# Rescheduling of the output-projection weight splits and output tiles beside attention, with their low parts moved from Pool subtraction to the accumulating DMA

A Trainium2 kernel in raw Bass, reviewed for correctness before it was run.

## The reference

~~~python
import jax, jax.numpy as jnp
from jax import lax
import numpy as np
import math
D_MODEL = 1024
BATCH = 1
SEQ = 512
DEPTH = 2
N_META = 16
D_MIX = D_MODEL
D_CONV = D_MIX // 2
CONV_WIDTH = 31
N_HEADS = 8
HEAD_DIM = 64
D_ATTN = N_HEADS * HEAD_DIM
N_IDX_HEADS = 8
IDX_DIM = 64
TOPK_MAX = 256
ROPE_THETA = 10000.0
Q_BLOCK = 64
POS_BLOCK = 128
LN_EPS = 1e-5
IDX_SCALE = IDX_DIM ** -0.5
IDX_W_SCALE = N_IDX_HEADS ** -0.5
DEEPNORM_ALPHA = (2.0 * DEPTH) ** 0.25
DEEPNORM_BETA = (8.0 * DEPTH) ** -0.25
IN_SIZES = [D_CONV, D_CONV, D_CONV, D_ATTN, D_ATTN, D_ATTN, D_ATTN,
            N_IDX_HEADS * IDX_DIM, IDX_DIM, N_IDX_HEADS]
D_IN = sum(IN_SIZES)
IN_SPLITS = [sum(IN_SIZES[:i + 1]) for i in range(len(IN_SIZES) - 1)]
def layer_norm(x, g, b):
    xf = x.astype(jnp.float32)
    mu = jnp.mean(xf, axis=-1, keepdims=True)
    var = jnp.mean(jnp.square(xf - mu), axis=-1, keepdims=True)
    y = (xf - mu) * lax.rsqrt(var + LN_EPS) * g.astype(jnp.float32) + b.astype(jnp.float32)
    return y.astype(x.dtype)
def rope_tables(length, dim):
    inv_freq = ROPE_THETA ** (-jnp.arange(0, dim, 2, dtype=jnp.float32) / dim)
    ang = jnp.arange(length, dtype=jnp.float32)[:, None] * inv_freq[None, :]
    return jnp.cos(ang), jnp.sin(ang)
def apply_rope(x, cos, sin):
    half = x.shape[-1] // 2
    x1, x2 = x[..., :half], x[..., half:]
    out = jnp.concatenate([x1 * cos - x2 * sin, x2 * cos + x1 * sin], axis=-1)
    return out.astype(x.dtype)
def conformer_conv_branch(a, g, z, w_dw, b_dw, ln_g, ln_b):
    u = a * jax.nn.sigmoid(g)
    u = lax.conv_general_dilated(
        u, w_dw[:, None, :].astype(u.dtype), window_strides=(1,),
        padding=[(CONV_WIDTH - 1, 0)],
        dimension_numbers=('NWC', 'WIO', 'NWC'),
        feature_group_count=D_CONV) + b_dw
    u = jax.nn.silu(layer_norm(u, ln_g, ln_b))
    return u * jax.nn.silu(z)
def dsa_sparse_attention(q, k, v, qi, ki, wi, topk):
    B, L = q.shape[0], q.shape[1]
    nb = L // Q_BLOCK
    key_pos = jnp.arange(L)
    ki32 = ki.astype(jnp.float32)
    def to_blocks(t):
        return jnp.moveaxis(t.reshape((B, nb, Q_BLOCK) + t.shape[2:]), 1, 0)
    def one_block(args):
        qb, qib, wib, start = args
        q_pos = start + jnp.arange(Q_BLOCK)
        causal = key_pos[None, :] <= q_pos[:, None]
        logits = jnp.einsum('bqhd,bsd->bqhs', qib.astype(jnp.float32), ki32) * IDX_SCALE
        score = jnp.einsum('bqhs,bqh->bqs', jax.nn.relu(logits),
                           wib.astype(jnp.float32) * IDX_W_SCALE)
        score = jnp.where(causal[None], score, -jnp.inf)
        _, idx = lax.top_k(score, topk)
        valid = idx <= q_pos[None, :, None]
        kg = jax.vmap(lambda kk, ii: kk[ii])(k, idx)
        vg = jax.vmap(lambda vv, ii: vv[ii])(v, idx)
        s = jnp.einsum('bqhd,bqkhd->bqhk', qb, kg).astype(jnp.float32) * (HEAD_DIM ** -0.5)
        s = jnp.where(valid[:, :, None, :], s, -jnp.inf)
        p = jax.nn.softmax(s, axis=-1).astype(v.dtype)
        return jnp.einsum('bqhk,bqkhd->bqhd', p, vg)
    starts = jnp.arange(nb) * Q_BLOCK
    out = lax.map(one_block, (to_blocks(q), to_blocks(qi), to_blocks(wi), starts))
    return jnp.moveaxis(out, 0, 1).reshape(B, L, D_ATTN)
def first_inputs(seed: int = 0) -> dict:
    key = jax.random.key(seed)
    ks = jax.random.split(key, 10)
    f32 = jnp.float32
    x = jax.random.normal(ks[0], (BATCH, SEQ, D_MODEL), f32)
    meta_tokens = jax.random.normal(ks[1], (N_META, D_MODEL), f32)
    w_in = jax.random.normal(ks[2], (DEPTH, D_MODEL, D_IN), f32) * D_MODEL ** -0.5
    conv_w = jax.random.normal(ks[3], (DEPTH, CONV_WIDTH, D_CONV), f32) * CONV_WIDTH ** -0.5
    conv_b = 0.01 * jax.random.normal(ks[4], (DEPTH, D_CONV), f32)
    conv_ln_g = 1.0 + 0.01 * jax.random.normal(ks[5], (DEPTH, D_CONV), f32)
    conv_ln_b = 0.01 * jax.random.normal(ks[6], (DEPTH, D_CONV), f32)
    w_out = jax.random.normal(ks[7], (DEPTH, D_MIX, D_MODEL), f32) * (D_MIX ** -0.5) * DEEPNORM_BETA
    post_ln_g = 1.0 + 0.01 * jax.random.normal(ks[8], (DEPTH, D_MODEL), f32)
    post_ln_b = 0.01 * jax.random.normal(ks[9], (DEPTH, D_MODEL), f32)
    return {"x": x, "meta_tokens": meta_tokens, "w_in": w_in, "conv_w": conv_w,
            "conv_b": conv_b, "conv_ln_g": conv_ln_g, "conv_ln_b": conv_ln_b,
            "w_out": w_out, "post_ln_g": post_ln_g, "post_ln_b": post_ln_b}
def first_block(x, meta_tokens, w_in, conv_w, conv_b, conv_ln_g, conv_ln_b, w_out,
              post_ln_g, post_ln_b):
    B, S, D = x.shape
    L = S + N_META
    topk = min(TOPK_MAX, L // 4)
    Lp = -(-L // POS_BLOCK) * POS_BLOCK
    meta = jnp.broadcast_to(meta_tokens[None].astype(x.dtype), (B, N_META, D))
    h = jnp.concatenate([meta, x, jnp.zeros((B, Lp - L, D), x.dtype)], axis=1)
    cos, sin = rope_tables(Lp, HEAD_DIM)
    cos_h, sin_h = cos[:, None, :], sin[:, None, :]
    for l in range(DEPTH):
        proj = jnp.einsum('bld,de->ble', h, w_in[l])
        a, g, zc, q, k, v, za, qi, ki, wi = jnp.split(proj, IN_SPLITS, axis=-1)
        y_conv = conformer_conv_branch(a, g, zc, conv_w[l], conv_b[l], conv_ln_g[l], conv_ln_b[l])
        q = apply_rope(q.reshape(B, Lp, N_HEADS, HEAD_DIM), cos_h, sin_h)
        k = apply_rope(k.reshape(B, Lp, N_HEADS, HEAD_DIM), cos_h, sin_h)
        v = v.reshape(B, Lp, N_HEADS, HEAD_DIM)
        qi = apply_rope(qi.reshape(B, Lp, N_IDX_HEADS, IDX_DIM), cos_h, sin_h)
        ki = apply_rope(ki, cos, sin)
        y_attn = dsa_sparse_attention(q, k, v, qi, ki, wi, topk) * jax.nn.silu(za)
        y = jnp.einsum('ble,ed->bld', jnp.concatenate([y_conv, y_attn], axis=-1), w_out[l])
        h = layer_norm(DEEPNORM_ALPHA * h + y, post_ln_g[l], post_ln_b[l])
    return h[:, N_META:L]
DEPTH_2 = 1
GRID_W = 64
N_Q_HEADS = 8
N_KV_HEADS = 2
GQA_GROUP = N_Q_HEADS // N_KV_HEADS
ATTN_WIDTH = N_Q_HEADS * HEAD_DIM
KV_WIDTH = N_KV_HEADS * HEAD_DIM
Q_BLOCK_2 = 128
AXIAL_DIM = HEAD_DIM // 2
CHUNK = 128
N_GROUPS = 8
GMLP_WIDTH = 512
GROUP_DIM = GMLP_WIDTH // N_GROUPS
N_BRANCHES = 2
EPS = 1e-6
IN_SIZES_2 = (ATTN_WIDTH, KV_WIDTH, KV_WIDTH, ATTN_WIDTH,
            GMLP_WIDTH, GMLP_WIDTH, GMLP_WIDTH, N_BRANCHES * D_MODEL)
IN_WIDTH = sum(IN_SIZES_2)
IN_SPLITS_2 = tuple(int(s) for s in np.cumsum(IN_SIZES_2)[:-1])
def rmsnorm(x, gain):
    x32 = x.astype(jnp.float32)
    y = x32 * lax.rsqrt(jnp.mean(x32 * x32, axis=-1, keepdims=True) + EPS)
    return (y * gain.astype(jnp.float32)).astype(x.dtype)
def layernorm(x, gain, bias):
    x32 = x.astype(jnp.float32)
    mu = jnp.mean(x32, axis=-1, keepdims=True)
    var = jnp.mean(jnp.square(x32 - mu), axis=-1, keepdims=True)
    y = (x32 - mu) * lax.rsqrt(var + EPS)
    return (y * gain.astype(jnp.float32) + bias.astype(jnp.float32)).astype(x.dtype)
def rope_half(x, ang):
    n = x.shape[-1] // 2
    x1, x2 = x[..., :n], x[..., n:]
    cos, sin = jnp.cos(ang).astype(x.dtype), jnp.sin(ang).astype(x.dtype)
    return jnp.concatenate([x1 * cos - x2 * sin, x1 * sin + x2 * cos], axis=-1)
def axial_rope(x, row_ang, col_ang):
    return jnp.concatenate([rope_half(x[..., :AXIAL_DIM], row_ang),
                            rope_half(x[..., AXIAL_DIM:], col_ang)], axis=-1)
def block_attention(q, k, v):
    B, S = q.shape[0], q.shape[1]
    n_blk = S // Q_BLOCK_2
    scale = 1.0 / math.sqrt(HEAD_DIM)
    qb = q.reshape(B, n_blk, Q_BLOCK_2, N_KV_HEADS, GQA_GROUP, HEAD_DIM).transpose(1, 0, 3, 4, 2, 5)
    kt = k.transpose(0, 2, 1, 3)
    vt = v.transpose(0, 2, 1, 3)
    def one_block(q_blk):
        s = jnp.einsum('bhgqd,bhkd->bhgqk', q_blk, kt).astype(jnp.float32) * scale
        p = jax.nn.softmax(s, axis=-1).astype(vt.dtype)
        return jnp.einsum('bhgqk,bhkd->bhgqd', p, vt)
    o = lax.map(one_block, qb)
    return o.transpose(1, 0, 4, 2, 3, 5).reshape(B, S, ATTN_WIDTH)
def hybrid_layer(x, norm_gain, w_in, q_gain, k_gain, w_proj_attn,
                 ln_v_gain, ln_v_bias, w_spatial, b_spatial, w_proj_gmlp,
                 b_merge, w_out):
    B, S, _ = x.shape
    rows = S // GRID_W
    h = rmsnorm(x, norm_gain)
    z = jnp.einsum('bsd,de->bse', h, w_in)
    q, k, v, gate_a, u_in, v_in, gate_b, g_merge = jnp.split(z, IN_SPLITS_2, axis=-1)
    row_idx = jnp.repeat(jnp.arange(rows, dtype=jnp.float32), GRID_W)
    col_idx = jnp.tile(jnp.arange(GRID_W, dtype=jnp.float32), rows)
    inv_freq = ROPE_THETA ** (-jnp.arange(0, AXIAL_DIM, 2, dtype=jnp.float32) / AXIAL_DIM)
    row_ang = (row_idx[:, None] * inv_freq)[:, None, :]
    col_ang = (col_idx[:, None] * inv_freq)[:, None, :]
    q = axial_rope(rmsnorm(q.reshape(B, S, N_Q_HEADS, HEAD_DIM), q_gain), row_ang, col_ang)
    k = axial_rope(rmsnorm(k.reshape(B, S, N_KV_HEADS, HEAD_DIM), k_gain), row_ang, col_ang)
    v = v.reshape(B, S, N_KV_HEADS, HEAD_DIM)
    attn = block_attention(q, k, v) * jax.nn.silu(gate_a)
    y_a = jnp.einsum('bse,ed->bsd', attn, w_proj_attn)
    u = jax.nn.gelu(u_in)
    vv = layernorm(jax.nn.gelu(v_in), ln_v_gain, ln_v_bias)
    vv = vv.reshape(B, S // CHUNK, CHUNK, N_GROUPS, GROUP_DIM)
    v_mix = jnp.einsum('gij,bcjgd->bcigd', w_spatial, vv) + b_spatial.T[:, :, None]
    gm = u * v_mix.reshape(B, S, GMLP_WIDTH) * jax.nn.silu(gate_b)
    y_b = jnp.einsum('bse,ed->bsd', gm, w_proj_gmlp)
    g = jax.nn.sigmoid(g_merge.reshape(B, S, N_BRANCHES, D_MODEL) + b_merge)
    y = g[:, :, 0, :] * y_a + g[:, :, 1, :] * y_b
    return x + jnp.einsum('bsd,de->bse', y, w_out)
def second_inputs(seed: int = 0) -> dict:
    key = jax.random.key(seed)
    ks = jax.random.split(key, 16)
    L = DEPTH_2
    nrm = lambda k, shape, fan: jax.random.normal(k, shape, jnp.float32) * (fan ** -0.5)
    return {
        "x": jax.random.normal(ks[0], (BATCH, SEQ, D_MODEL), jnp.float32),
        "norm_gain": 1.0 + 0.05 * jax.random.normal(ks[1], (L, D_MODEL), jnp.float32),
        "w_in": nrm(ks[2], (L, D_MODEL, IN_WIDTH), D_MODEL),
        "q_gain": 1.0 + 0.05 * jax.random.normal(ks[3], (L, HEAD_DIM), jnp.float32),
        "k_gain": 1.0 + 0.05 * jax.random.normal(ks[4], (L, HEAD_DIM), jnp.float32),
        "w_proj_attn": nrm(ks[5], (L, ATTN_WIDTH, D_MODEL), ATTN_WIDTH),
        "ln_v_gain": 1.0 + 0.05 * jax.random.normal(ks[6], (L, GMLP_WIDTH), jnp.float32),
        "ln_v_bias": 0.02 * jax.random.normal(ks[7], (L, GMLP_WIDTH), jnp.float32),
        "w_spatial": nrm(ks[8], (L, N_GROUPS, CHUNK, CHUNK), CHUNK),
        "b_spatial": 1.0 + 0.05 * jax.random.normal(ks[9], (L, N_GROUPS, CHUNK), jnp.float32),
        "w_proj_gmlp": nrm(ks[10], (L, GMLP_WIDTH, D_MODEL), GMLP_WIDTH),
        "b_merge": 0.02 * jax.random.normal(ks[11], (L, N_BRANCHES, D_MODEL), jnp.float32),
        "w_out": nrm(ks[12], (L, D_MODEL, D_MODEL), D_MODEL),
        "final_gain": 1.0 + 0.05 * jax.random.normal(ks[13], (D_MODEL,), jnp.float32),
    }
def second_block(x, norm_gain, w_in, q_gain, k_gain, w_proj_attn, ln_v_gain, ln_v_bias,
              w_spatial, b_spatial, w_proj_gmlp, b_merge, w_out, final_gain):
    for l in range(DEPTH_2):
        x = hybrid_layer(x, norm_gain[l], w_in[l], q_gain[l], k_gain[l], w_proj_attn[l],
                         ln_v_gain[l], ln_v_bias[l], w_spatial[l], b_spatial[l],
                         w_proj_gmlp[l], b_merge[l], w_out[l])
    return rmsnorm(x, final_gain)
def setup_inputs(seed=0):
    out = dict(first_inputs(seed))
    for name, value in second_inputs(seed + 1).items():
        if name != "x":
            out[name + "_2"] = value
    return out
def reference(
    x, meta_tokens, w_in, conv_w, conv_b, conv_ln_g, conv_ln_b, w_out, post_ln_g, post_ln_b,
    norm_gain_2, w_in_2, q_gain_2, k_gain_2, w_proj_attn_2, ln_v_gain_2, ln_v_bias_2,
    w_spatial_2, b_spatial_2, w_proj_gmlp_2, b_merge_2, w_out_2, final_gain_2,
):
    x = first_block(
        x, meta_tokens, w_in, conv_w, conv_b, conv_ln_g, conv_ln_b, w_out, post_ln_g, post_ln_b,
    )
    return second_block(
        x, norm_gain_2, w_in_2, q_gain_2, k_gain_2, w_proj_attn_2, ln_v_gain_2, ln_v_bias_2,
        w_spatial_2, b_spatial_2, w_proj_gmlp_2, b_merge_2, w_out_2, final_gain_2,
    )
_drawn_inputs = setup_inputs
def setup_inputs(seed=0):
    import zlib
    import numpy as np
    out = dict(_drawn_inputs(seed))
    spreads = {}
    factors = {'conv_b': 8.0,
     'conv_ln_g': 8.0,
     'conv_ln_b': 8.0,
     'post_ln_g': 3.804,
     'post_ln_b': 3.414,
     'q_gain_2': 22.035,
     'k_gain_2': 8.0,
     'ln_v_gain_2': 23.06,
     'ln_v_bias_2': 57.509,
     'b_spatial_2': 22.08,
     'b_merge_2': 8.0}
    for name, (base, spread) in spreads.items():
        noise = np.random.default_rng([zlib.crc32(name.encode()), seed]).standard_normal(out[name].shape)
        drawn = base * np.exp(spread * noise) if base else spread * noise
        out[name] = __import__('jax').numpy.asarray(drawn.astype(out[name].dtype))
    for name, factor in factors.items():
        out[name] = (out[name] * factor).astype(out[name].dtype)
    return out
~~~

## The kernel before

This version passed the check below.

Parts that the change does not touch are left out, as marked.

~~~python
from contextlib import ExitStack
import numpy as np
import concourse.bass as bass
from concourse import mybir
ALU = mybir.AluOpType
ACT = mybir.ActivationFunctionType
F32 = mybir.dt.float32
F32R = mybir.dt.float32r
BF16 = mybir.dt.bfloat16
P = 128
D = 1024
KD = D // P
SEQ = 512
META = 16
L = META + SEQ
PAD = 30
TAP_COUNT = PAD + 1
DC = 512
CT = DC // P
HEADS = 8
HD = 64
TOPK = 132
DEPTH = 2
ALPHA = (2.0 * DEPTH) ** 0.25
LN_EPS = 1e-5
EPS = 1e-6
SCALE = HD ** -0.5
IDX_SCALE = HD ** -0.5
IDX_W_SCALE = HEADS ** -0.5
THETA = 10000.0
GRID_W = 64
AXIAL = HD // 2
GROUPS = 8
GD = DC // GROUPS
START = [0, 16, 144, 272, 400]
SIZE = [16, 128, 128, 128, 128]
END = [s + n for s, n in zip(START, SIZE)]
TILES = range(5)
MAIN = range(1, 5)
REST = 64
SCORE_AT = [None, 0, 144, 416, 816]
SCORES = 816 + END[4]
MASK0_AT = SCORES
FILL = -3.0e38
MARK = -3.3e38
NO_MATCH = 3.3e38
HIDE = -1.0e30
BLOCK = 2048
RING = 4
BY_DVE = 2
FIRST_X = ((0, 1), (1, 2), (2, 4), (4, 6), (6, 8))
FIRST_W = ((0, 2), (2, 4), (4, 8))
FIRST_PIECES = (("x", 0), ("w", 0), ("x", 1), ("w", 1), ("x", 2), ("w", 2), ("x", 3), ("x", 4))
PASSES = ((0, 0), (0, 1), (1, 0))
def query_tiles(l):
    return TILES if l == 0 else MAIN
def column_halves(first):
    mid = first + (L - first) // 2
    return (first, mid), (mid, L)
WHOLE = 2
def gate_columns(l, part):
    first = META if l else 0
    return (first, L) if part == WHOLE else column_halves(first)[part]
def one_bank(l, name):
    return l == 2 or name == "qi" or (l == 1 and name == "q")
def weight_stream():
    blocks, uses = [], []
    def pairs(l, *names):
        for name in names:
            for c in (0, 2):
                blocks.append(((l, name, c), BLOCK, (l, name, c + 1)))
            uses.extend((l, name, c) for c in range(CT))
    def halves(l, name, tiles):
        for half in range(2):
            blocks.append(((l, name, half), BLOCK, (l, name, tiles[-1])))
        uses.extend((l, name, t) for t in tiles)
    def output(l, tiles):
        for n in range(2):
            for half in range(2):
                blocks.append(((l, "wo", n, half), BLOCK, (l, "wo", n, tiles[-1])))
            uses.extend((l, "wo", n, t) for t in tiles)
    def early_output(l, tiles):
        blocks.append(((l, "wo", 0, 0), BLOCK, (l, "wo", 0, 4, "conv")))
        blocks.append(((l, "wo", 1, 0), BLOCK, (l, "wo", 1, 4, "conv")))
        for n in range(2):
            blocks.append(((l, "wo", n, 1), BLOCK, (l, "wo", n, 4)))
        for n in range(2):
            uses.extend((l, "wo", n, t) for t in tiles if t < 4)
        uses.extend([(l, "wo", 0, 4, "conv"), (l, "wo", 1, 4, "conv"), (l, "wo", 0, 4), (l, "wo", 1, 4)])
    def conv_input(l, c):
        for name in ("a", "g"):
            blocks.append(((l, name, c), BLOCK, (l, name, c + 1)))
        if l == c == 0:
            uses.extend((l, name, cc) for name in ("a", "g") for cc in (c, c + 1))
        else:
            uses.extend((l, name, cc) for cc in (c, c + 1) for name in ("a", "g"))
    def gates_in_one_bank(l):
        blocks.append(((l, "za", 0), BLOCK, (l, "za", 1, WHOLE)))
        blocks.append(((l, "zc", 0), BLOCK, (l, "zc", 1, WHOLE)))
        blocks.append(((l, "za", 2), BLOCK, (l, "za", 3, 1)))
        blocks.append(((l, "zc", 2), BLOCK, (l, "zc", 3, 1)))
        uses.extend((l, name, c, WHOLE) for name in ("za", "zc") for c in (0, 1))
        uses.extend((l, name, c, half) for half in range(2) for name in ("za", "zc") for c in (2, 3))
    def gates(l, name):
        for c in (0, 2):
            blocks.append(((l, name, c), BLOCK, (l, name, c + 1, 1)))
        if name == "za":
            uses.extend((l, name, c + i, half) for c in (0, 2) for half in range(2) for i in range(2))
        else:
            uses.extend((l, name, c, half) for half in range(2) for c in range(CT))
    for l in range(DEPTH):
        conv_input(l, 0)
        pairs(l, "qi")
        blocks.append(((l, "ki", 0), KD * (HD + HEADS), (l, "ki", 0)))
        uses.append((l, "ki", 0))
        conv_input(l, 2)
        pairs(l, "q", "k")
        halves(l, "v", TILES)
        if l == 0:
            gates(l, "za")
            gates(l, "zc")
        else:
            gates_in_one_bank(l)
        early_output(l, query_tiles(l))
    l = DEPTH
    blocks.append(((l, "kv", 0), BLOCK, (l, "kv", 3)))
    for half in range(2):
        blocks.append(((l, "q", half), BLOCK, (l, "q", 3)))
    uses.extend((l, name, t) for name in ("kv", "q") for t in range(4))
    for name in ("vin", "u", "gb"):
        halves(l, name, range(4))
    pairs(l, "ga")
    for c in range(0, 2 * KD, 2):
        blocks.append(((l, "gm", c), BLOCK, (l, "gm", c + 1)))
        uses.extend([(l, "gm", c), (l, "gm", c + 1)])
    for d in (0, 4):
        for name in ("yb", "ya"):
            blocks.append(((l, name, d), BLOCK, (l, name, d + 3)))
        uses.extend((l, name, d + i) for i in range(4) for name in ("yb", "ya"))
    output(l, range(4))
    return blocks, uses
BLOCKS, USES = weight_stream()
NUMBER = {key: n for n, (key, _, _) in enumerate(BLOCKS)}
SPLIT_AT = {}
for _n in range(RING, len(BLOCKS)):
    _at = USES.index(BLOCKS[_n - RING][2]) + 1
    if USES[_at] in SPLIT_AT and USES[_at][1] != "wo":
        _at += 1
    SPLIT_AT.setdefault(USES[_at], []).append(_n)
V_CONVW = 0
V_CONVB = V_CONVW + DEPTH * TAP_COUNT * CT
V_CLNG = V_CONVB + DEPTH * CT
V_CLNB = V_CLNG + DEPTH * CT
V_BMERGE = V_CLNB + DEPTH * CT
V_BSPAT = V_BMERGE + 2 * KD
V_COUNT = V_BSPAT + GROUPS
def attention_items(l):
    return [(t, hd) for t in query_tiles(l) for hd in range(HEADS)]
BESIDE_INDEX = (("a", 2), ("g", 2), ("a", 3), ("g", 3))
INDEX_ORDER = (4, 3, 2, 1)
GATES_AHEAD = {0: (("za", 0, 0), ("za", 1, 0), ("za", 0, 1), ("za", 1, 1)),
               1: (("za", 0, WHOLE), ("za", 1, WHOLE))}
GATE_BANKS_AHEAD = {0: "ABCD", 1: "AB"}
GATE_ITEMS = {0: (0, 1, 2, 3, 4, 5, 6, 7, 8, 10, 12, 14), 1: (0, 2, 4, 5, 6, 7, 8, 10, 12, 14)}
GATE_BANKS = {0: "ABABABABAAAA", 1: "ABABABAAAA"}
GATES_AT = {
    0: (("za", 2, 0), ("za", 3, 0), ("za", 2, 1), ("za", 3, 1),
        ("zc", 0, 0), ("zc", 1, 0), ("zc", 2, 0), ("zc", 3, 0),
        ("zc", 0, 1), ("zc", 1, 1), ("zc", 2, 1), ("zc", 3, 1)),
    1: (("zc", 0, WHOLE), ("zc", 1, WHOLE), ("za", 2, 0), ("za", 3, 0), ("zc", 2, 0), ("zc", 3, 0),
        ("za", 2, 1), ("za", 3, 1), ("zc", 2, 1), ("zc", 3, 1)),
}
SPLIT_THIRD = {0: ("zc", 0), 1: ("za", 2)}
def gate_needed(l, name, t):
    return l, name, CT - 1, 0 if END[t] <= gate_columns(l, 0)[1] else 1
CONV_AT = {
    0: ((0, 8, "D"), (1, 10, "C"), (2, 12, "B"), (3, 14, "D"), (4, 16, "C")),
    1: ((1, 8, "D"), (2, 10, "B"), (3, 12, "C"), (4, 14, "D")),
}
OUTPUT_AT = {
    0: ((17, 0, 0, "A"), (19, 0, 1, "B"), (22, 1, 0, "A"), (25, 1, 1, "B"), (27, 0, 2, "A"), (29, 1, 2, "A"),
        (34, 0, 3, "A"), (36, 1, 3, "A")),
    1: ((17, 0, 1, "A"), (19, 0, 2, "B"), (21, 1, 1, "A"), (23, 1, 2, "A"), (26, 0, 3, "A"), (28, 1, 3, "A")),
}
META_AT = ((14, "attn"), (14, "conv"))
POST_AT = {0: ((0, 26), (1, 28), (2, 32), (3, 38)), 1: ((1, 22), (2, 26), (3, 30))}
OUTPUT_CONV_AT = {0: 38, 1: 30}
OUTPUT_BANK = (("A", 1), ("B", 1))
INPUT_BANK = {0: ("D", "C", "D", "C", "D"), 1: (None, "D", "C", "D", "C")}
KV_AND_Q = (("kv", 0), ("kv", 1), ("kv", 2), ("q", 0, 0), ("kv", 3), ("q", 1, 0), ("q", 2, 0), ("q", 3, 0),
            ("q", 0, 1), ("q", 1, 1), ("q", 2, 1), ("q", 3, 1))
KV_BANK = (("A", 0), ("B", 0), ("A", 1), ("B", 1))
Q_BANK = (("A", 0), ("B", 0), ("A", 1), ("D", 0))
LO_BY_POOL = {NUMBER[key] for key in ((0, "wo", 0, 1), (0, "wo", 1, 1), (1, "a", 0), (1, "g", 0),
                                      (1, "wo", 0, 1), (1, "wo", 1, 1), (2, "kv", 0), (2, "q", 0))}
SPLITS_AT = {
    0: ((0, 1, ("zc", 2)), (2, 3, ("wo", 0, 0)), (5, 6, ("wo", 1, 0)), (12, 13, ("wo", 0, 1)), (17, 19, ("wo", 1, 1))),
    1: ((0, 1, ("zc", 2)), (2, 3, ("wo", 0, 0)), (7, 8, ("wo", 1, 0)), (12, 13, ("wo", 0, 1)), (17, 17, ("wo", 1, 1))),
}
TAPS = [(0, tap) for tap in range(11)]
for _i in range(TAP_COUNT - 11):
    TAPS += [(0, 11 + _i), (1, _i)]
TAPS += [(1, tap) for tap in range(TAP_COUNT - 11, TAP_COUNT)]
TAPS += [(2, tap) for tap in range(15)]
for _i in range(TAP_COUNT - 15):
    TAPS += [(2, 15 + _i), (3, _i)]
TAPS += [(3, tap) for tap in range(TAP_COUNT - 15, TAP_COUNT)]
TAPS_MASKED = 90
TAPS_AHEAD = 97
TAPS_BY_ITEM = (4, 3, 4, 3, 4, 3, 3, 3)
assert TAPS_AHEAD + sum(TAPS_BY_ITEM) == len(TAPS)
def attention_extras(l):
    tiles = list(query_tiles(l))
    n = len(attention_items(l))
    todo = {engine: [[] for _ in range(n)] for engine in ("pe", "act", "dve_early", "dve_middle", "dve", "pool")}
    for gate in GATES_AHEAD[l][len(GATES_AHEAD[l]) // 2:]:
        todo["dve"][0].append(gate)
    for i, gate, buf in zip(GATE_ITEMS[l], GATES_AT[l], GATE_BANKS[l]):
        todo["pe"][i].append((*gate, buf))
        todo["act"][i].append(gate)
        todo["dve"][i + 1].append(gate)
    first = TAPS_AHEAD
    for i, count in enumerate(TAPS_BY_ITEM):
        todo["dve"][i].append(("taps", first, first + count))
        first += count
    todo["pe"][4].append(("affine rows",))
    todo["act"][4].append(("affine rows",))
    for t, i, buf in CONV_AT[l]:
        todo["pe"][i].append(("fwd", t, buf))
        todo["dve"][i + 1].append(("stats", t))
        todo["pool"][i + 1].append(("deviation", "conv", t))
        todo["dve_early"][i + 2].append(("norm", t))
        todo["pe"][i + 3].append(("back", t, buf))
        todo["act"][i + 3].append(("tanh", t))
        todo["dve_middle"][i + 4].append(("y", "conv", t))
        todo["act"][i + 4].append(("hi", "conv", t))
        todo["pool"][i + 5].append(("lo", "conv", t))
    for j, t in enumerate(tiles[:-1]):
        i = (j + 1) * HEADS + 1
        todo["dve_middle"][i].append(("y", "attn", t))
        todo["act"][i].append(("hi", "attn", t))
        todo["pool"][i + 1].append(("lo", "attn", t))
    for i, j, key in SPLITS_AT[l]:
        todo["act"][i].append(("split", NUMBER[(l, *key)], 0))
        todo["act"][j].append(("split", NUMBER[(l, *key)], 1))
        todo["pool"][j].append(("weights", NUMBER[(l, *key)]))
    for i, part, t, buf in OUTPUT_AT[l]:
        todo["pe"][i].append(("wo", part, t, buf))
        todo["dve"][i + 1].append(("residual", part, t))
    for t, i in POST_AT[l]:
        todo["dve"][i].append(("aggregate", t))
        todo["pool"][i].append(("deviation", "post", t))
        todo["dve"][i + 1].append(("post", t))
        if l == DEPTH - 1:
            todo["act"][i + 1].append(("square", t))
            todo["pool"][i + 1].append(("input", t))
    todo["pe"][OUTPUT_CONV_AT[l]].append(("wo conv", 0))
    if l == 0:
        todo["pool"][12].append(("clear", 0))
        for i, part in META_AT:
            todo["act"][i].append(("meta", part))
    return todo
Y_SLOT = {"attn": 0, "conv": 1}
SHIFT_USES = [(l, name, c) for l in range(DEPTH)
              for name, c in [("g", 0), ("g", 1)] + [("qi", c) for c in range(CT)] + [("ki", 0), ("g", 2), ("g", 3)]
              + [(name, c) for name in ("q", "k") for c in range(CT)]]
SHIFT_AT = {use: n for n, use in enumerate(SHIFT_USES)}
class Signal:
    def __init__(self, sem, counted):
        self.sem = sem
        self.counted = counted
        self.steps = {}
    def mark(self, step):
        assert step not in self.steps, step
        self.steps[step] = len(self.steps) + 1
        return self.sem
    def at(self, step):
        if self.counted is None:
            return 1
        return self.counted[step]
def build(nc, io, counted):
    with ExitStack() as ctx:
        signals = {}
        known_bufs = counted["psum"] if counted else None
        psum_of = {}
        def signal(name):
            s = Signal(ctx.enter_context(nc.semaphore(name)), counted[name] if counted else None)
            signals[name] = s
            return s
        where = [1152]
        def sb(name, shape, dtype=F32, at=None):
            size = 2 if dtype == BF16 else 4
            n = size
            for s in shape[1:]:
                n *= s
            n = -(-n // 32) * 32
            offset = where[0] if at is None else at
            if at is None:
                where[0] += n
            return nc.alloc_sbuf_tensor_at(name, shape, dtype, offset=offset)
        whi = [sb(f"w_hi{i}", [P, BLOCK], F32R) for i in range(RING)]
        RAW_AT = where[0]
        raw = [sb(f"w_raw{i}", [P, BLOCK]) for i in range(RING)]
        wlo = [sb(f"w_lo{i}", [P, BLOCK], F32R, at=RAW_AT + 4 * BLOCK * i) for i in range(RING)]
        xhi = sb("x_hi", [P, KD, L], F32R)
        xlo = sb("x_lo", [P, KD, L], F32R)
        H_AT = where[0]
        h = sb("h", [P, 5, D])
        ident = sb("ident", [P, P])
        COS_AT = where[0]
        cos = sb("cos", [P, L])
        sin = sb("sin", [P, L])
        vec = sb("vec", [P, V_COUNT])
        bmerge = sb("b_merge_half", [P, 2 * KD])
        widx = sb("w_idx", [P, 4, HEADS])
        stats = sb("stats", [P, 5, 2, 6])
        meanvar = sb("meanvar", [P, 5, 2])
        veps = sb("var_eps", [P, 16])
        rstd = sb("rstd", [P, 16])
        squares = sb("qk_squares", [P, 4, 10])
        unit = sb("qk_unit", [P, 4, 10])
        minus_half = sb("minus_half", [P, 16])
        top8 = sb("top8", [P, 4, 8])
        nmax = sb("neg_max", [P, 4])
        psums = sb("prob_sums", [P, 8])
        rsums = sb("prob_rsums", [P, 4])
        BLOCK2_AT = where[0]
        U_AT = where[0]
        u = sb("u", [P, CT, 560])
        ACC_AT = where[0]
        acc = sb("conv_acc", [P, CT, L])
        ln_g = sb("post_ln_g", [P, D], at=ACC_AT)
        ln_b = sb("post_ln_b", [P, D], at=ACC_AT + 4 * D)
        assert 2 * D <= CT * L
        zc = sb("zc", [P, CT, L])
        QI_AT = where[0]
        qi = sb("q_idx", [P, CT, L])
        za = sb("za", [P, CT, L], at=QI_AT)
        Q_AT = where[0]
        q = sb("q", [P, CT, L])
        relu = [sb(f"relu{i}", [P, L], at=Q_AT + 4 * L * i) for i in range(8)]
        K_AT = where[0]
        k = sb("k", [P, CT, L])
        xt0 = sb("x_first", [P, KD, L], at=Q_AT)
        hn = [sb("h_normed0", [P, D], at=K_AT + 4 * D), sb("h_normed1", [P, D], at=where[0])]
        v = sb("v", [P, 5, DC])
        XS_AT = where[0]
        xs = [sb(f"shifted{i}", [P, L]) for i in range(4)]
        cnorm = [None] + [sb(f"conv_normed{t}", [P, DC], at=XS_AT + 2048 * (t - 1)) for t in MAIN]
        SC_AT = where[0]
        score = sb("score", [P, SCORES])
        pt = [sb("probs_t0", [P, 640], at=SC_AT), sb("probs_t1", [P, 640], at=SC_AT + 2560),
              sb("probs_t2", [P, SEQ], at=U_AT + 128), sb("probs_t3", [P, SEQ], at=U_AT + 4 * 560 + 128)]
        pt_meta = [pt[0][0:META, SEQ:SEQ + P], pt[1][0:META, SEQ:SEQ + P],
                   sb("probs_t2_meta", [P, P], at=U_AT + 8 * 560 + 128)[0:META, :],
                   sb("probs_t3_meta", [P, P], at=U_AT + 8 * 560 + 640)[0:META, :]]
        square = sb("square", [P, D], at=SC_AT)
        KI_AT = where[0]
        ki = sb("k_idx", [P, L])
        mask = sb("mask", [P, SCORES + 16], BF16)
        WIT_AT = where[0]
        wit = sb("w_idx_t", [P, L])
        E_AT = where[0]
        e = [sb(f"exps{i}", [P, L]) for i in range(4)]
        yt = [sb(f"y_part{i}", [P, CT, P]) for i in range(2)]
        SL_AT = where[0]
        cgain, cbias = sb("conv_gain", [P, DC]), sb("conv_bias", [P, DC])
        TH_AT = where[0]
# ... lines 369 to 380 left out
        TABLES_AT = where[0]
# ... lines 382 to 408 left out
        TG_AT = where[0]
# ... lines 410 to 418 left out
        bank = {x: ctx.enter_context(nc.psum_tensor(f"psum_{x}", [P, 2, 512], F32)) for x in "ABCD"}
# ... lines 420 to 422 left out
        raw_loaded = [ctx.enter_context(nc.semaphore(f"raw_loaded{i}")) for i in range(RING)]
        consts_loaded = ctx.enter_context(nc.semaphore("consts_loaded"))
        xt0_loaded = [ctx.enter_context(nc.semaphore(f"xt0_loaded{i}")) for i in range(len(FIRST_X))]
        w0_loaded = [ctx.enter_context(nc.semaphore(f"w0_loaded{i}")) for i in range(len(FIRST_W) - 1)]
        h_loaded = ctx.enter_context(nc.semaphore("h_loaded"))
        ln_loaded = ctx.enter_context(nc.semaphore("ln_loaded"))
        gain_loaded = ctx.enter_context(nc.semaphore("gain_loaded"))
        block2_loaded = ctx.enter_context(nc.semaphore("block2_loaded"))
        mix_loaded = ctx.enter_context(nc.semaphore("mix_loaded"))
        stored = ctx.enter_context(nc.semaphore("stored"))
        weights_minus = signal("weights_minus")
        weights_lo = [ctx.enter_context(nc.semaphore(f"weights_lo{i}")) for i in range(RING)]
# ... lines 435 to 466 left out
        TAKEN_BY_DVE = {"za", "zc", "fwd", "back", "S", "wo", "xT", "vmix", "gmT", "ya", "yb", "qkT"}
# ... lines 468 to 477 left out
        def _(sp):
            def load_weights(n):
                key, width, _ = BLOCKS[n]
                if n >= RING:
                    sp.wait_ge(psum_full.sem, psum_full.at(BLOCKS[n - RING][2]))
# ... lines 483 to 525 left out
            for n in range(3, len(BLOCKS)):
                key = BLOCKS[n][0]
                if key == (0, "v", 0):
                    sp.dma_start(h[0:META, 0, :], io["meta_tokens"]).then_inc(h_loaded, 16)
                    sp.dma_start(h[:, 1:5, :], io["x"][0].rearrange("(t p) d -> p t d", p=P)).then_inc(h_loaded, 16)
                if key == (1, "a", 0):
                    load_post_ln(0)
                if key == (2, "kv", 0):
                    load_post_ln(1)
                    load_block2()
                load_weights(n)
                if key == (2, "vin", 0):
                    load_mix()
            for t in range(4):
# ... lines 540 to 544 left out
        def _(act):
            def split_hi(n, part=None):
                width = BLOCKS[n][1]
                a, b = {None: (0, width), 0: (0, width // 2), 1: (width // 2, width)}[part]
                act.wait_ge(raw_loaded[n % RING], 16 * (n // RING + 1))
                if n < BY_DVE or n in LO_BY_POOL:
                    for half in (0, 1) if part is None else (part,):
                        a, b = half * BLOCK // 2, (half + 1) * BLOCK // 2
# ... lines 553 to 638 left out
            def gate_tanh(l, name, c, half):
                use = (l, name, c, half)
                a, b = gate_columns(l, half)
                if l == 1 and name == "zc":
                    act.wait_ge(y_made.sem, y_made.at((0, "conv", 4)))
                act.activation({"za": za, "zc": zc}[name][:, c, a:b], full(use)[:, 0, 0:b - a], ACT.Tanh, scale=0.5) \
                    .then_inc(exp_made.mark(use), 1)
            def take_v(l, t):
# ... lines 647 to 727 left out
            for l in range(DEPTH):
# ... lines 729 to 762 left out
                exps(l, 1)
                split_hi(NUMBER[(l, *SPLIT_THIRD[l])])
                for gate in ahead[len(ahead) // 2:]:
                    gate_tanh(l, *gate)
# ... lines 767 to 785 left out
                def gates(i):
                    for op in todo[i]:
                        if op[0] in ("za", "zc"):
                            gate_tanh(l, *op)
                for i in range(0, n, 2):
# ... lines 791 to 798 left out
                    woven(i + 1)
                after = NUMBER[(l + 1, "a" if l < DEPTH - 1 else "kv", 0)]
                y_hi(l, "attn", 4)
                split_hi(after)
# ... lines 803 to 817 left out
            def take_rows(name, t):
                use = (2, name, t)
                ps = full(use)
                if name == "q":
                    act.activation(qrow[t][:, 0:8, :], ps[:, 0, :].rearrange("p (h d) -> p h d", d=HD), ACT.Copy) \
                        .then_inc(act_took.mark(use), 1)
                elif name == "kv":
                    act.activation(qrow[t][:, 8:10, :], ps[:, 0, 0:P].rearrange("p (h d) -> p h d", d=HD), ACT.Copy)
                    act.activation(v2[:, t, :], ps[:, 0, P:2 * P], ACT.Copy).then_inc(act_took.mark(use), 1)
# ... lines 827 to 882 left out
            for t in range(4):
                take_rows("kv", t)
                if t == 2:
                    x_hi(DEPTH - 1, 4)
                    split_hi(NUMBER[(2, "vin", 0)])
            split_hi(NUMBER[(2, "vin", 1)])
            for t in range(4):
                take_rows("q", t)
# ... lines 891 to 926 left out
            next_blocks((2, "ya", 7))
            next_blocks((2, "wo", 0, 0))
            def half_squares(half, t):
                act.wait_ge(dve_took.sem, dve_took.at((2, "wo", half, t)))
                act.activation(tg[:, KD + 2 * t + half, :], h[:, t + 1, 512 * half:512 * half + 512], ACT.Square,
                               scale=D ** -0.5, accum_out=psums[:, 4 * half + t:4 * half + t + 1]) \
# ... lines 933 to 941 left out
        def _(pool):
# ... lines 943 to 996 left out
            for l in range(DEPTH):
# ... lines 998 to 1022 left out
                for t in MAIN:
                    a = SCORE_AT[t] + START[t]
                    pool.wait_ge(mask_made.sem, mask_made.at((l, t)))
                    pool.affine_select(out=mask[:, a:a + P], in_=mask[:, a:a + P], compare_op=ALU.is_ge,
                                       fill=HIDE, base=0, pattern=[[-1, P]], channel_multiplier=1) \
                        .then_inc(causal_done.mark((l, "mask", t)), 1)
                split_lo(NUMBER[(l, *SPLIT_THIRD[l])])
                for ops in extras[l]["pool"]:
                    for op in ops:
                        if op[0] == "deviation":
                            ln_deviation((l, *op[1:]), op[2], SIZE[op[2]])
                        elif op[0] == "weights":
                            if op[1] in LO_BY_POOL:
                                subtract_hi(op[1])
                            else:
# ... lines 1038 to 1045 left out
                part_low(l, "attn", 4)
                after = NUMBER[(l + 1, "a" if l < DEPTH - 1 else "kv", 0)]
                subtract_hi(after)
                subtract_hi(after + 1)
# ... lines 1050 to 1053 left out
            def unit_scale(name, t):
# ... lines 1055 to 1060 left out
                pool.tensor_tensor(unit[:, t, h0:h1], squares[:, t, h0:h1], minus_half[:, h0:h1], ALU.pow) \
                    .then_inc(rstd_made.mark(step), 1)
            split_lo(NUMBER[(2, "vin", 0)])
            for t in range(4):
                unit_scale("k", t)
            split_lo(NUMBER[(2, "vin", 1)])
            for t in range(4):
                unit_scale("q", t)
# ... lines 1069 to 1078 left out
            for d in range(KD):
                next_blocks((2, "yb", d))
                next_blocks((2, "ya", d))
            next_blocks((2, "wo", 0, 0))
            for t in range(4):
                pool.wait_ge(exp_made.sem, exp_made.at(("out", 0, t)))
# ... lines 1085 to 1095 left out
        def _(pe):
# ... lines 1097 to 1099 left out
            def claim(use, buf, banks=(0, 1)):
                before = {last_use[buf, b] for b in banks if (buf, b) in last_use}
                for prev in sorted(before, key=str):
                    pe.wait_ge(*taken(prev))
                for b in banks:
# ... lines 1105 to 1110 left out
            def weights(n):
                if 0 < n < BY_DVE:
                    pe.wait_ge(first_lo.sem, first_lo.at((n, 1)))
                elif n in LO_BY_POOL:
                    pe.wait_ge(pool_lo.sem, pool_lo.at((n, 1)))
                elif n:
                    added = [m for m in range(n % RING, n + 1, RING) if m >= BY_DVE and m not in LO_BY_POOL]
                    pe.wait_ge(weights_lo[n % RING], 16 * len(added))
                return whi[n % RING], wlo[n % RING]
            x = (xhi, xlo)
            def channel_weights(l, name, c):
                if name == "ki":
                    n, width, cols, at = NUMBER[(l, "ki", 0)], HD + HEADS, HD + HEADS, 0
                else:
                    n, width, cols, at = NUMBER[(l, name, c - c % 2)], 2 * P, P, c % 2 * P
                w = [part[:, 0:KD * width].rearrange("p (k c) -> p k c", k=KD) for part in weights(n)]
                return w, cols, at
# ... lines 1128 to 1170 left out
            def meta_values(l):
# ... lines 1172 to 1174 left out
                for half in range(2):
                    w = [part[:, :].rearrange("p (k c) -> p k c", k=4) for part in weights(NUMBER[(l, "v", 0)] + half)]
                    for kk in range(4):
                        mm = meta_product(ps, meta_pair[0], 4 * half + kk, w[0][:, kk, :], w[1][:, kk, :])
# ... lines 1179 to 1292 left out
            def output_half(l, n, half, t, ps):
                part = ("conv", "attn")[half]
                pe.wait_ge(part_lo.sem, part_lo.at((l, part, t)))
                w = [block_[:, :].rearrange("p (k c) -> p k c", k=4) for block_ in weights(NUMBER[(l, "wo", n, half)])]
                if t == 0:
                    pe.wait_ge(meta_paired.sem, meta_paired.at((l, part)))
# ... lines 1299 to 1307 left out
            def output_rows(l, n, t, buf, bank_=1):
                use = (l, "wo", n, t)
                ps = claim(use, buf, (bank_,))[:, 0, :]
                output_half(l, n, 0, t, ps)
                output_half(l, n, 1, t, ps).then_inc(psum_full.mark(use), 1)
            def output_conv(l, n):
                buf, at = OUTPUT_BANK[n]
                ps = claim((l, "wo", n, 4), buf, (at,))[:, 0, :]
                output_half(l, n, 0, 4, ps).then_inc(psum_full.mark((l, "wo", n, 4, "conv")), 1)
            def output_attn(l, n):
                buf, at = OUTPUT_BANK[n]
                output_half(l, n, 1, 4, bank[buf][:, at, :]).then_inc(psum_full.mark((l, "wo", n, 4)), 1)
            def x_ready(l, t):
                pe.wait_ge(dve_took.sem, dve_took.at((l, "xT", t)))
            for l in range(DEPTH):
# ... lines 1323 to 1384 left out
                for t in MAIN:
                    rows((l, "v", t), NUMBER[(l, "v", 0)], x, (t - 1) * P, 2)
                todo = extras[l]["pe"]
                n = len(items[l])
# ... lines 1389 to 1392 left out
                def woven(i):
                    for op in todo[i]:
                        if op[0] in ("za", "zc"):
                            gate_half(l, *op)
                        elif op[0] == "fwd":
# ... lines 1398 to 1400 left out
                        elif op[0] == "affine rows":
                            turn_affine(l)
                        elif op[0] == "wo":
                            output_rows(l, *op[1:])
                        else:
# ... lines 1406 to 1430 left out
            SPARE = "B", (1,)
# ... lines 1432 to 1489 left out
            def branch(name, d, buf=None):
                use = (2, name, d)
                n = NUMBER[(2, name, d - d % 4)]
                w = [part[:, :].rearrange("p (k c) -> p k c", k=CT) for part in weights(n)]
                parts = (attn_hi, attn_lo) if name == "ya" else (mlp_hi, mlp_lo)
# ... lines 1495 to 1500 left out
            def query_half(t, half):
                use = (2, "q", t)
                buf, at = Q_BANK[t]
                ps = (bank[buf][:, at:at + 1, :] if half else claim(use, buf, (at,)))[:, 0, :]
                w = [part[:, :].rearrange("p (k c) -> p k c", k=4) for part in weights(NUMBER[(2, "q", 0)] + half)]
                for kk in range(4):
                    kt = 4 * half + kk
# ... lines 1508 to 1512 left out
            for name, t, *half in KV_AND_Q:
                if name == "kv":
                    x_ready(1, t + 1)
                    buf, at = KV_BANK[t]
                    rows((2, "kv", t), NUMBER[(2, "kv", 0)], x, META + P * t, 1, 2 * P, 0, KD, banks=(buf, (at,)))
                    if t == 2:
                        turn_rows(1, 4)
# ... lines 1520 to 1522 left out
            for name in ("vin", "u", "gb"):
                for t in range(4):
                    rows((2, name, t), NUMBER[(2, name, 0)], x, META + P * t, 2)
                    if name == "u":
                        turn_qk(t)
# ... lines 1528 to 1554 left out
            for half in range(2):
                for t in range(4):
                    def merged(kt):
                        pe.wait_ge(lo_made.sem, lo_made.at((2, "y", kt)))
                    rows((2, "wo", half, t), NUMBER[(2, "wo", half, 0)], x, P * t, 2,
                         waits=merged if half + t == 0 else None)
        @block.vector
        def _(dve):
# ... lines 1563 to 1715 left out
            def gate(l, name, c, half):
                use = (l, name, c, half)
                a, b = gate_columns(l, half)
                dst = {"za": za, "zc": zc}[name][:, c, a:b]
                dve.wait_ge(exp_made.sem, exp_made.at(use))
                dve.scalar_tensor_tensor(dst, dst, 1.0, psum(use)[:, 0, 0:b - a], ALU.add, ALU.mult) \
                    .then_inc(dve_took.mark(use), 1)
            def y_part(l, part, t):
# ... lines 1724 to 1736 left out
                else:
# ... lines 1738 to 1742 left out
                    dve.wait_ge(dve_took.sem, dve_took.at(use))
                    dve.wait_ge(dve_took.sem, dve_took.at(gate_needed(l, "zc", t)))
                    dve.scalar_tensor_tensor(dst, z, 0.25, zc[:, :, START[t]:END[t]], ALU.mult, ALU.mult) \
                        .then_inc(y_made.mark((l, part, t)), 1)
            def residual(l, half, t):
                use = (l, "wo", half, t)
                n = SIZE[t]
                ps = full(use)
# ... lines 1751 to 1813 left out
            for l in range(DEPTH):
# ... lines 1815 to 1832 left out
                def woven(i):
                    for op in todo[i]:
                        if op[0] in ("za", "zc"):
                            gate(l, *op)
                        elif op[0] == "taps":
# ... lines 1838 to 1903 left out
            def qk_squares(t, name):
                h0, h1 = (0, HEADS) if name == "q" else (HEADS, HEADS + 2)
                row, step = qrow[t][:, h0:h1, :], (2, name + "sq", t)
                dve.wait_ge(act_took.sem, act_took.at((2, "q" if name == "q" else "kv", t)))
                if t:
                    dve.wait_ge(stats_made.sem, stats_made.at((2, name, t - 1)))
# ... lines 1910 to 2025 left out
            def last_residual(half, t):
                use = (2, "wo", half, t)
                ps = full(use)
                dst = h[:, t + 1, half * 512:half * 512 + 512]
                dve.scalar_tensor_tensor(dst, ps[:, 0, :], 0.5, dst, ALU.mult, ALU.add).then_inc(dve_took.mark(use), 1)
            def last_gain(half, t):
                dve.wait_ge(dve_took.sem, dve_took.at((2, "wo", half, t)))
                part = slice(512 * half, 512 * half + 512)
                dve.tensor_tensor(tg[:, 2 * t + half, :], h[:, t + 1, part], fgain[:, part], ALU.mult) \
# ... lines 2035 to 2109 left out
def pack_weights(i):
    sizes = [512, 512, 512, 512, 512, 512, 512, 512, 64, 8]
    names = ["a", "g", "zc", "q", "k", "v", "za", "qi", "ki", "wi"]
    at = dict(zip(names, np.cumsum([0] + sizes)))
    names2 = ["q", "kv", "ga", "u", "vin", "gb", "gm"]
    at2 = dict(zip(names2, np.cumsum([0, 512, 256, 512, 512, 512, 512])))
    out = np.empty((len(BLOCKS), P, BLOCK), np.asarray(i["w_in"]).dtype)
    for n, (key, _, _) in enumerate(BLOCKS):
        l, name, x = key[0], key[1], key[2]
        if l < DEPTH:
            w = i["w_in"][l]
            if name == "wo":
                out[n] = half_block(i["w_out"][l], key[3], 512 * x)
            elif name == "v":
                out[n] = half_block(w, x, at["v"])
# ... lines 2125 to 2128 left out
        else:
            w = i["w_in_2"][0]
            if name == "wo":
                out[n] = half_block(i["w_out_2"][0], key[3], 512 * x)
            elif name in ("ya", "yb"):
                out[n] = half_block(i["w_proj_attn_2" if name == "ya" else "w_proj_gmlp_2"][0], 0, P * x)
# ... lines 2135 to 2146 left out
def kernel(**inputs):
# ... lines 2148 to 2164 left out
    def program(counted):
        nc = bacc.Bacc("TRN2", target_bir_lowering=False, num_devices=1, dynamic_dma_scratch_size=1024)
        io = {name: nc.dram_tensor(f"in_{name}", a.shape, mybir.dt.from_np(a.dtype), kind="ExternalInput").ap()
              for name, a in arrays.items()}
        io["out"] = nc.dram_tensor("out_0", (1, SEQ, D), F32, kind="ExternalOutput").ap()
# ... lines 2170 to 2176 left out
~~~

## The change

In both layers of the first block, the low halves of output-projection blocks `("wo", 0, 1)` and `("wo", 1, 1)` were made by a Pool subtraction. The change takes them out of `LO_BY_POOL`, so they follow the accumulating-DMA path that most weight blocks already use, and Pool has less to do beside attention. Most of the ACT splits of these blocks move to later items in `SPLITS_AT`. The first output tiles in `OUTPUT_AT` move one or two items later to match.

~~~diff
--- before.py
+++ after.py
@@ -177,11 +177,11 @@
     0: ((0, 8, "D"), (1, 10, "C"), (2, 12, "B"), (3, 14, "D"), (4, 16, "C")),
     1: ((1, 8, "D"), (2, 10, "B"), (3, 12, "C"), (4, 14, "D")),
 }
 OUTPUT_AT = {
-    0: ((17, 0, 0, "A"), (19, 0, 1, "B"), (22, 1, 0, "A"), (25, 1, 1, "B"), (27, 0, 2, "A"), (29, 1, 2, "A"),
+    0: ((19, 0, 0, "A"), (21, 0, 1, "B"), (23, 1, 0, "A"), (25, 1, 1, "B"), (27, 0, 2, "A"), (29, 1, 2, "A"),
         (34, 0, 3, "A"), (36, 1, 3, "A")),
-    1: ((17, 0, 1, "A"), (19, 0, 2, "B"), (21, 1, 1, "A"), (23, 1, 2, "A"), (26, 0, 3, "A"), (28, 1, 3, "A")),
+    1: ((18, 0, 1, "A"), (19, 0, 2, "B"), (21, 1, 1, "A"), (23, 1, 2, "A"), (26, 0, 3, "A"), (28, 1, 3, "A")),
 }
 META_AT = ((14, "attn"), (14, "conv"))
 POST_AT = {0: ((0, 26), (1, 28), (2, 32), (3, 38)), 1: ((1, 22), (2, 26), (3, 30))}
 OUTPUT_CONV_AT = {0: 38, 1: 30}
@@ -190,13 +190,12 @@
 KV_AND_Q = (("kv", 0), ("kv", 1), ("kv", 2), ("q", 0, 0), ("kv", 3), ("q", 1, 0), ("q", 2, 0), ("q", 3, 0),
             ("q", 0, 1), ("q", 1, 1), ("q", 2, 1), ("q", 3, 1))
 KV_BANK = (("A", 0), ("B", 0), ("A", 1), ("B", 1))
 Q_BANK = (("A", 0), ("B", 0), ("A", 1), ("D", 0))
-LO_BY_POOL = {NUMBER[key] for key in ((0, "wo", 0, 1), (0, "wo", 1, 1), (1, "a", 0), (1, "g", 0),
-                                      (1, "wo", 0, 1), (1, "wo", 1, 1), (2, "kv", 0), (2, "q", 0))}
+LO_BY_POOL = {NUMBER[key] for key in ((1, "a", 0), (1, "g", 0), (2, "kv", 0), (2, "q", 0))}
 SPLITS_AT = {
-    0: ((0, 1, ("zc", 2)), (2, 3, ("wo", 0, 0)), (5, 6, ("wo", 1, 0)), (12, 13, ("wo", 0, 1)), (17, 19, ("wo", 1, 1))),
-    1: ((0, 1, ("zc", 2)), (2, 3, ("wo", 0, 0)), (7, 8, ("wo", 1, 0)), (12, 13, ("wo", 0, 1)), (17, 17, ("wo", 1, 1))),
+    0: ((0, 1, ("zc", 2)), (2, 3, ("wo", 0, 0)), (5, 6, ("wo", 1, 0)), (13, 15, ("wo", 0, 1)), (17, 19, ("wo", 1, 1))),
+    1: ((0, 1, ("zc", 2)), (2, 3, ("wo", 0, 0)), (7, 8, ("wo", 1, 0)), (13, 15, ("wo", 0, 1)), (17, 19, ("wo", 1, 1))),
 }
 TAPS = [(0, tap) for tap in range(11)]
 for _i in range(TAP_COUNT - 11):
     TAPS += [(0, 11 + _i), (1, _i)]
~~~

## The check

The check is the build for the chip, then a run in the instruction-level simulator with its race detector on. The run must end, and the outputs must be finite and agree with the reference within bounds. The ways it can end:

A. it passes
B. a data race: two accesses to the same memory (SBUF, PSUM or DRAM) that nothing orders, a PSUM bank conflict among them
C. a semaphore race: a wait that different increments can meet, or an increment or clear that is not ordered with a wait and can change what the wait sees
D. deadlock or hang: instructions wait on each other for ever, whether the build finds the cycle, the simulator stops, or the run times out
E. NaN or inf turns up in an output or on the way
F. wrong values: finite, but they differ from the reference by more than the check allows
G. a read of memory that was never written or still holds another tile's data, or an access out of bounds
H. the build refuses the kernel: no space, an operand or instruction that the hardware rules do not allow, or a check of the builder such as low-precision accumulation
I. the chip stops the program with an error

## The review, before the run

Highest risk is the change of path for four weight blocks. PE chooses its wait in `weights(n)`. A block in `LO_BY_POOL` waits on `pool_lo`; any other from `BY_DVE` on waits on `weights_lo[n % RING]` for `16 * len(added)`. `added`, the branch in `split_hi` and the Pool branch `if op[1] in LO_BY_POOL` all read the same set, so the counts move together. The part-wise DMA path is already in use: `("zc", 2)`, `("wo", 0, 0)` and `("wo", 1, 0)` pass through `SPLITS_AT` outside `LO_BY_POOL`. One DMA of 16 per block agrees with the formula.

Sign or scale of the low part: in the passing version `output_half` adds half 0 (DMA path) and half 1 (Pool path) into the same PSUM rows. The two paths must therefore yield interchangeable `whi`/`wlo`. Safe.

Shared `weights_lo` semaphore: the DMA of block n+4 needs its raw load, which waits on `psum_full.at(BLOCKS[n - RING][2])`. PE reaches that last use only after its own wait on block n. No two increments on one slot are in flight together. That chain also orders the reuse of `whi` and of the aliased `raw`/`wlo`.

Weight arrival, layer 0: `wo 0 1` loads after `("zc", 1, 1)` at PE item 10, and splits at 13 and 15. Pool issues the DMA at 15 and PE first uses the block at 19. `wo 1 1` loads after item 14, splits at 17 and 19, and is used at 23.

Weight arrival, layer 1: `wo 0 1` loads after `("za", 3, 1)` at item 10, splits at 13 and 15, and is used at 18. `wo 1 1` loads after item 14, splits at 17 and 19, and is used at 21.

The tightest chain is the last: ACT item 19, Pool item 19, DMA, PE item 21. ACT walks items in pairs, so a late split could close a cycle with PE. An existing chain has the same shape: ACT `("hi", "attn", 2)` at item 17, Pool `lo` at 18, PE `(19, 0, 2, "B")`. Parity and distance agree, so no new cycle.

Pool order: at layer 0 item 15 the list is `lo conv 1`, `deviation conv 3`, then the weights. They depend on ACT item 14, DVE item 15 and ACT item 15. None of these needs a later Pool item.

PSUM bank 1 of A and B: `claim` waits for the previous user's `taken`. Layer 0 A is used at 19, 23, 27, with residuals at DVE 20, 24, 28. B is used at 21 and 25, with the first residual at 22. Layer 1 A is used at 18, 21, 23, with residuals at 19, 22, 24. No slack is shorter than the existing 21 to 23 pair.

Part operands: layer 0 tile 1 needs `part_lo` of attention from Pool 18, and PE now asks at 21. Tile 0 needs `meta_paired` from ACT 14, and PE asks at 19. Layer 1 tile 1 needs Pool 13 (conv) and Pool 10 (attention), and PE asks at 18. All are explicit waits, so losing the `pool_lo` wait removes no needed edge that the shown code reveals.

Layer norm: `POST_AT` aggregates layer 0 tile 0 at DVE 26, after residuals at 20 and 24. Tile 1 aggregates at 28, after 22 and 26. Layer 1 tile 1 aggregates at 22, and its residual is appended earlier in that same list.

Last reads: only layer 0 tile 0 has its final output product moved, from item 22 to 23. Its residual still precedes the post-norm that leads to the next layer's input. The order of output uses is unchanged, so `BLOCKS` last uses remain true.

Numerics: the low part is the same fp32 difference by either route, and shapes and dtypes are unchanged. SWDGE issues at Pool 15 and 19 are far apart, so descriptor pressure does not rise. The DMA skill page says to wait for the full 16, and the code does.

Least trusted: the layer 1 `wo 1 1` chain, and the hidden bodies of `split_hi` and `split_lo`.

Chances: A 89%, B 3%, C 1.5%, D 3.5%, E 0.5%, F 1%, G 0.5%, H 0.7%, I 0.3%.

Forecast: A.

## The result

The version passed the check. It also gave the right result on a Trainium2 chip.

## An earlier try

An earlier version of this change deadlocked:

~~~text
DeadlockException: Deadlock detected!
simulate(): machine quiescent with 38 timeline(s) still parked — deadlock:
  core 0 I-11123: parked on SemWait { wait: SyncWait { sync_type: semaphore, id: 131, ant_name: Some("exp_made"), wait_mode: sem_ge_imm, wait_value: Some(107), wait_reg: None }, receive_overhead_ns: 7 }
  core 0 I-11125: parked on DeviceAcquire { device: Engine { engine: DVE, component: WAIT_STAGE }, role: OTHER, parts: DeviceParts { mask: 65535, mode: 0 } }
  core 0 I-11127: parked on DeviceAcquire { device: Engine { engine: DVE, component: WAIT_STAGE }, role: OTHER, parts: DeviceParts { mask: 65535, mode: 0 } }
  core 0 I-11129: parked on DeviceAcquire { device: Engine { engine: DVE, component: WAIT_STAGE }, role: OTHER, parts: DeviceParts { mask: 65535, mode: 0 } }
  core 0 I-11131: parked on DeviceAcquire { device: Engine { engine: DVE, component: WAIT_STAGE }, role: OTHER, parts: DeviceParts { mask: 65535, mode: 0 } }
  core 0 I-11133: parked on DeviceAcquire { device: Engine { engine: DVE, component: WAIT_STAGE }, role: OTHER, parts: DeviceParts { mask: 65535, mode: 0 } }
[cut]
~~~

From that version to this one:

~~~diff
--- before.py
+++ after.py
@@ -174,22 +174,22 @@
 def gate_needed(l, name, t):
     return l, name, CT - 1, 0 if END[t] <= gate_columns(l, 0)[1] else 1
 CONV_AT = {
     0: ((0, 8, "D"), (1, 10, "C"), (2, 12, "B"), (3, 14, "D"), (4, 16, "C")),
     1: ((1, 8, "D"), (2, 10, "B"), (3, 12, "C"), (4, 14, "D")),
 }
 OUTPUT_AT = {
     0: ((19, 0, 0, "A"), (21, 0, 1, "B"), (23, 1, 0, "A"), (25, 1, 1, "B"), (27, 0, 2, "A"), (29, 1, 2, "A"),
         (34, 0, 3, "A"), (36, 1, 3, "A")),
-    1: ((19, 0, 1, "A"), (21, 0, 2, "B"), (23, 1, 1, "A"), (25, 1, 2, "B"), (26, 0, 3, "A"), (28, 1, 3, "A")),
+    1: ((18, 0, 1, "A"), (19, 0, 2, "B"), (21, 1, 1, "A"), (23, 1, 2, "A"), (26, 0, 3, "A"), (28, 1, 3, "A")),
 }
 META_AT = ((14, "attn"), (14, "conv"))
-POST_AT = {0: ((0, 26), (1, 28), (2, 32), (3, 38)), 1: ((1, 24), (2, 28), (3, 30))}
+POST_AT = {0: ((0, 26), (1, 28), (2, 32), (3, 38)), 1: ((1, 22), (2, 26), (3, 30))}
 OUTPUT_CONV_AT = {0: 38, 1: 30}
 OUTPUT_BANK = (("A", 1), ("B", 1))
 INPUT_BANK = {0: ("D", "C", "D", "C", "D"), 1: (None, "D", "C", "D", "C")}
 KV_AND_Q = (("kv", 0), ("kv", 1), ("kv", 2), ("q", 0, 0), ("kv", 3), ("q", 1, 0), ("q", 2, 0), ("q", 3, 0),
             ("q", 0, 1), ("q", 1, 1), ("q", 2, 1), ("q", 3, 1))
 KV_BANK = (("A", 0), ("B", 0), ("A", 1), ("B", 1))
 Q_BANK = (("A", 0), ("B", 0), ("A", 1), ("D", 0))
 LO_BY_POOL = {NUMBER[key] for key in ((1, "a", 0), (1, "g", 0), (2, "kv", 0), (2, "q", 0))}
 SPLITS_AT = {
~~~

## Which parts matter

Each of these was run through the same check:

- the change without its part at lines 181 to 183 (from `0: ((17, 0, 0, "A"), (19, 0, 1, "B"), (22, 1, 0, "A"), (25, 1, 1, "B")`) of the kernel before: passed the check
- the change without its part at lines 194 to 198 (from `LO_BY_POOL = {NUMBER[key] for key in ((0, "wo", 0, 1), (0, "wo", 1, 1)`) of the kernel before: passed the check

## Why

**The path of the low parts.** The change takes four blocks out of `LO_BY_POOL`. By the block order these are 19 and 20 in layer 0 (`("wo", 0, 1)`, `("wo", 1, 1)`) and 40 and 41 in layer 1. PE now waits in `pe.wait_ge(weights_lo[n % RING], 16 * len(added))`:

- Block 19, slot 3: `added` is 3, 7, 11, 15, 19, so the wait is 80.
- Block 20, slot 0: 4, 8, 12, 16, 20, so 80.
- Block 40, slot 0: 4 to 40 in steps of 4, ten blocks, so 160.
- Block 41, slot 1: 5 to 41 in steps of 4 without block 21, which stays in the set; nine blocks, so 144.

Every later `weights_lo` wait that `weights(n)` makes on slots 3, 0 and 1 also rises, because `added` is computed from the same set that the ACT and Pool branches read. A constant edited by hand on one side would leave a wait too low (low part not landed) or too high (never met). Neither was run.

**Reuse of a slot.** Block 19 reloads after `psum_full.at(BLOCKS[n - RING][2])` for block 15, which is `("zc", 1, 1)` at PE item 10. Its split starts at ACT 13. Blocks 20 and 41 follow the use of `("zc", 3, 1)` at PE 14 and split from 17. Block 40 follows `("za", 3, 1)` at PE 10 and splits from 13. Splitting before the load could be issued would invite a cycle; that was not run.

**Timing of the first uses.** Pool handles the blocks at items 15 and 19. PE uses them at 19 and 23 in layer 0, and at 18 and 21 in layer 1. The run without the `OUTPUT_AT` part kept the old uses at 17 and 22, and 17 and 21, and passed. The later output tiles are therefore not needed to pass this check. The run without the `LO_BY_POOL` and `SPLITS_AT` part passed too, so neither part leans on the other.

**The order of tile work.** This is where the margin is thin. The earlier try had the same `LO_BY_POOL`, `SPLITS_AT` and layer 0 tables, and it deadlocked. Only layer 1 differed: `(19, 0, 1, "A"), (21, 0, 2, "B"), (23, 1, 1, "A"), (25, 1, 2, "B")` in `OUTPUT_AT`, and `((1, 24), (2, 28), (3, 30))` in `POST_AT`. There `("wo", 1, 1)` was first needed at PE 23, two items later than now, so a shorter time for that block to arrive is not what sets the try apart.

The version that passes keeps `POST_AT` as in the kernel before, and in layer 1 moves only the first output tile, from 17 to 18. Its residual moves to DVE 19. The next `OUTPUT_AT` claim of bank 1 of A is at PE 21 as before, and aggregation of tile 1 stays at DVE 22, after the second residual in the same list.

In the earlier try instruction I-11123, by the DVE instructions listed after it one of DVE's, was parked on `exp_made` at 107, and the listed ones waited for DVE's wait stage. In the shown code ACT marks `exp_made`, for instance in `gate_tanh`. If ACT alone marks it, ACT had not completed the instruction that makes that increment, and what held ACT is cut from the report.

One candidate is the `("square", t)` step. It follows `POST_AT` by one item, so the earlier try moved it from ACT 23 and 27 to 25 and 29. No run separates this from the move of the output tiles or the change of bank from "A" to "B", so the exact cycle is not settled.

## On a chip

The change also gave the right result on a Trainium2 chip. It makes four more blocks rely on accumulating DMAs, and the Trainium skill's "DMA: Bandwidth & Descriptors" says nothing holds the destination bytes while such a DMA reads and writes them. The semaphore waits are therefore the protection, and one good run on the chip does not explore every timing.

## The review in hindsight

The forecast of A was right. What decided it was following the switch through its printed readers (`added`, `split_hi`, the Pool branch), and checking that each reload precedes its split and each split its first use. The shared set and the block order bear these counts out.

The deadlock argument was weaker than its conclusion. "Parity and distance agree, so no new cycle" compares one chain with another that already works; it does not trace what ACT, DVE and Pool wait for in between. The review named "the layer 1 `wo 1 1` chain" as least trusted. The earlier try had that chain looser, with PE at 23 rather than 21, and still hung.

A further reason was visible in the diff. `POST_AT` is untouched, and in layer 1 only one output tile moves, by one item; this alone does not rule out a cycle through the moved splits. The review did check that aggregation follows the residuals, but did not use the fact that `POST_AT` stays in place; no run shows whether that alone avoids the deadlock.

## What to carry to other kernels

When a block moves from one producer path to another, recompute the cumulative semaphore value at every later wait on the same slot, and check that all sides take it from one source. When items move in a hand-made schedule across engines, trace the consumer side as well: here moving layer 1 output tiles together with their post steps, and one of the tiles from bank "A" to "B", deadlocked, although the weights had more time to arrive. A later use is not automatically safer, because it can shift another engine's work behind a wait.
